# A change to a kernel

A Trainium2 kernel in raw Bass for eight cores. Each change is traced through the code before it is run; then its result is given, and at the end why.

## The inputs

From the reference program:

~~~python
D_MODEL = 1024
BATCH = 8
SEQ = 2048
DEPTH = 1
DEC_BATCH = 128
DEC_SEQ = 1
N_META = 16
CHUNK = 64
HA = 4
DKA = 128
DVA = 128
CONV_A = 4
C_A = 2 * HA * DKA + HA * DVA
HB = 4
DKB = 128
DVB = 256
GATE_RANK = 16
GLA_GATE_NORM = 16.0
D_FF = 2816
CONV_F = 3
EPS = 1e-6
PROJ_SIZES = [HA * DKA, HA * DKA, HA * DVA, HA * DVA, HA, HA,
              HB * DKB, HB * DKB, HB * DVB, HB * DVB, GATE_RANK, D_MODEL, D_MODEL]
D_IN = int(sum(PROJ_SIZES))
def setup_inputs(seed: int = 0) -> dict:
    key = jax.random.key(seed)
    ks = jax.random.split(key, 32)
    nrm = lambda k, s, sc: jax.random.normal(k, s, jnp.float32) * sc
    gain = lambda k, s: 1.0 + 0.01 * jax.random.normal(k, s, jnp.float32)
    dt = jnp.exp(jax.random.uniform(ks[10], (DEPTH, HA), jnp.float32) * (jnp.log(0.1) - jnp.log(1e-3)) + jnp.log(1e-3))
    return {
        'x_prompt': nrm(ks[0], (BATCH, SEQ, D_MODEL), 1.0),
        'x_sample': nrm(ks[1], (DEC_BATCH, DEC_SEQ, D_MODEL), 1.0),
        'state_delta': nrm(ks[2], (DEPTH, DEC_BATCH, HA, DKA, DVA), 0.1),
        'state_delta_conv': nrm(ks[3], (DEPTH, DEC_BATCH, CONV_A - 1, C_A), 1.0),
        'state_gla': nrm(ks[4], (DEPTH, DEC_BATCH, HB, DKB, DVB), 0.1),
        'state_ffn_conv': nrm(ks[5], (DEPTH, DEC_BATCH, CONV_F - 1, D_FF), 1.0),
        'meta_tokens': nrm(ks[6], (N_META, D_MODEL), 1.0),
        'norm_mix': gain(ks[7], (DEPTH, D_MODEL)),
        'w_in': nrm(ks[8], (DEPTH, D_MODEL, D_IN), D_MODEL ** -0.5),
        'w_conv_a': nrm(ks[9], (DEPTH, CONV_A, C_A), CONV_A ** -0.5),
        'a_log': jnp.log(jax.random.uniform(ks[11], (DEPTH, HA), jnp.float32, 1.0, 16.0)),
        'dt_bias': dt + jnp.log(-jnp.expm1(-dt)),
        'w_gk2': nrm(ks[12], (DEPTH, GATE_RANK, HB * DKB), GATE_RANK ** -0.5),
        'b_gk': nrm(ks[13], (DEPTH, HB * DKB), 0.1),
        'onorm_a': gain(ks[14], (DEPTH, DVA)),
        'onorm_b': gain(ks[15], (DEPTH, DVB)),
        'w_a_out': nrm(ks[16], (DEPTH, HA * DVA, D_MODEL), (HA * DVA) ** -0.5),
        'w_b_out': nrm(ks[17], (DEPTH, HB * DVB, D_MODEL), (HB * DVB) ** -0.5),
        'w_o': nrm(ks[18], (DEPTH, D_MODEL, D_MODEL), D_MODEL ** -0.5),
        'norm_ffn': gain(ks[19], (DEPTH, D_MODEL)),
        'w_ffn_in': nrm(ks[20], (DEPTH, D_MODEL, 2 * D_FF), D_MODEL ** -0.5),
        'w_conv_f': nrm(ks[21], (DEPTH, CONV_F, D_FF), CONV_F ** -0.5),
        'b_conv_f': nrm(ks[22], (DEPTH, D_FF), 0.01),
        'w_ffn_out': nrm(ks[23], (DEPTH, D_FF, D_MODEL), D_FF ** -0.5),
        'norm_final': gain(ks[24], (D_MODEL,)),
    }
~~~

## The kernel

This version passes the check below. Parts that the changes do not touch are left out, as marked.

~~~python
import numpy as np
import concourse.bass as bass
import concourse.mybir as mybir
from concourse.bass_utils import run_bass_kernel_spmd
from contextlib import ExitStack
F32 = mybir.dt.float32
BF16 = mybir.dt.bfloat16
AF = mybir.ActivationFunctionType
ALU = mybir.AluOpType
D = 1024
NPC = 2064
NT = 2080
DEC0 = 2064
TILES = [(0, 16)] + [(16 + 128 * i, 128) for i in range(16)] + [(2064, 16)]
# ... lines 15 to 25 left out
        self.top = SB_BASE
# ... lines 27 to 54 left out
IN_SHAPES = {
# ... lines 56 to 61 left out
    "c_ident": [128, 128], "c_tribd": [128, 128], "c_blk": [128, 128], "c_mbig": [128, 128], "c_mneg": [128, 128],
    "c_tris": [128, 128], "c_trisuf": [128, 128], "c_m01": [128, 128], "c_sel": [16, 2048],
}
OUT_SHAPES = {
    "y_p": [2048, D], "y_s": [16, D], "nd_p": [4, 128, 128], "ndc_p": [3, 1536], "ng_p": [4, 128, 256],
    "nfc_p": [2, DFF], "nd_s": [16, 4, 128, 128], "ndc_s": [16, 3, 1536], "ng_s": [16, 4, 128, 256], "nfc_s": [16, 2, DFF],
}
def build():
    nc = bass.Bass("TRN2", target_bir_lowering=False)
    I = {k: nc.dram_tensor(k, v, F32, kind="ExternalInput").ap() for k, v in IN_SHAPES.items()}
    O = {k: nc.dram_tensor(k, v, F32, kind="ExternalOutput").ap() for k, v in OUT_SHAPES.items()}
    pe, act, dve, pool, sp = nc.tensor, nc.scalar, nc.vector, nc.gpsimd, nc.sync
    st = ExitStack()
    with st:
        sb = SbAlloc(nc)
        PB = [st.enter_context(nc.psum_tensor("pb%d" % b, [128, 512], F32)) for b in range(8)]
        stage_sems, n_sem = [], [0]
        def sem(name):
            n_sem[0] += 1
            stage_sems.append(nc.alloc_semaphore(name="%s_%d" % (name, n_sem[0])))
            return stage_sems[-1]
        def stage_end():
            nc.all_engine_barrier()
            nc.clear_and_free_semaphores(stage_sems)
            stage_sems.clear()
            nc.all_engine_barrier()
        def pbf(b):
            return PB[b][:, :].bitcast(BF16)
# ... lines 90 to 93 left out
        def tr(out, in_, ident):
            return pe.transpose(out, in_, ident)
        def af(out, in_, func, **kw):
            return act.activation(out=out, in_=in_, func=func, **kw)
# ... lines 98 to 103 left out
        def stt(out, in0, scalar, in1, op0, op1):
            return dve.scalar_tensor_tensor(out=out, in0=in0, scalar=scalar, in1=in1, op0=op0, op1=op1)
        def bc(col, n):
            return col.unsqueeze(2).broadcast_to([col.shape[0], col.shape[1], n])
        def tiles_upto(c):
            return sum(1 for (a, m) in TILES if a < c)
        def w_in_blk(c0, ncol):
            return I["w_in"][:, c0:c0 + ncol].rearrange("(k p) n -> p k n", p=128)
        cn = {}
        ld_c = sem("ld_c")
        cnames = ["c_ident", "c_tribd", "c_blk", "c_mbig", "c_mneg", "c_tris", "c_trisuf", "c_m01"]
        for k in cnames:
            cn[k] = sb(k, [128, 128], F32)
        ident_f = cn["c_ident"]
        ident_b = sb("ident_b", [128, 128], BF16)
        ones_f = sb("ones_f", [128, 128], F32)
        eps_col = sb("eps_col", [128, 4], F32)
        vec = sb("vecs", [128, 16], F32)
        onA_bc = sb("onA_bc", [128, 128], F32)
        onB_bc = sb("onB_bc", [128, 256], F32)
        oncol = sb("oncol", [128, 4], F32)
        wcaT = sb("wcaT", [128, 12, 4], F32)
        m_x1 = sb.top
        hT = sb("hT", [128, 8, NT], BF16)
        oaT = sb("oaT", [128, 4, NT], BF16)
        m_ob = sb.top
        obT = sb("obT", [128, 8, NT], BF16)
        decqb = sb("decqb", [128, 8, 16], F32)
        m_lr = sb.top
        lrbT = sb("lrbT", [17, NT], F32)
        wgk = sb("wgk", [17, 512], F32)
# ... lines 135 to 158 stand in the diff
                i = tr(PB[0][:, cc * 4:cc * 4 + 4], wca_sb[0:4, cc * 128:(cc + 1) * 128], ident_f[0:4, 0:4])
            i.then_inc(p_wca, 1)
        def act_consts():
            act.wait_ge(ld_c, 16 * n_ld_c)
# ... lines 163 to 179 stand in the diff
            ld_nw, a_sq, a_ln, a_rs, a_ev = sem("ld_nw"), sem("a_sq"), sem("a_ln"), sem("a_rs"), sem("a_ev")
            d_hb, d_ev, p_tr = sem("d_hb"), sem("d_ev"), sem("p_tr")
            hb = [sb("hb%d" % i, [128, D], BF16) for i in range(2)]
            jk = sb("jk", [128, 2, D], BF16)
            nst = sb("nst", [128, 18, 4], F32)
            def sp_norm():
                sp.dma_start(out=wt[:, :], in_=wt_src).then_inc(ld_nw, 16)
                if x_src is None:
                    return
                for ti in range(18):
                    n = TILES[ti][1]
                    if ti >= 2:
                        sp.wait_ge(d_hb, ti - 1)
                    sp.dma_start(out=x_of(ti), in_=x_src(ti)).then_inc(x_in[ti % 2], 16)
            def act_norm():
                for ti in range(18):
                    c0, n = TILES[ti]
                    if x_src is not None:
                        act.wait_ge(x_in[ti % 2], 16 * (ti // 2 + 1))
                    if ti >= 2:
                        act.wait_ge(a_sq, ti - 1)
                    af(jk[0:n, ti % 2, :], x_of(ti), AF.Square, accum_out=nst[0:n, ti, 0:1])
                    af(nst[0:n, ti, 3:4], eps_col[0:n, 0:1], AF.Copy).then_inc(a_sq, 1)
                    act.wait_ge(a_sq, ti + 1)
                    af(nst[0:n, ti, 1:2], nst[0:n, ti, 0:1], AF.Ln, scale=1.0 / D, bias=eps_col[0:n, 0:1]).then_inc(a_ln, 1)
                    act.wait_ge(a_ln, ti + 1)
                    af(nst[0:n, ti, 2:3], nst[0:n, ti, 1:2], AF.Exp, scale=-0.5).then_inc(a_rs, 1)
# ... lines 207 to 209 left out
            def act_ev(ti):
                c0, n = TILES[ti]
                act.wait_ge(p_tr, ti + 1)
                af(dst[:, :, c0:c0 + n], pbf(1).rearrange("p (k c) -> p k c", k=8)[:, :, 0:n], AF.Copy).then_inc(a_ev, 1)
            def dve_norm():
                dve.wait_ge(ld_nw, 16)
                for ti in range(18):
                    c0, n = TILES[ti]
                    dve.wait_ge(a_rs, ti + 1)
                    if ti >= 2:
                        dve.wait_ge(p_tr, ti - 1)
                    stt(hb[ti % 2][0:n, :], x_of(ti), nst[0:n, ti, 2:3], wt[0:n, :], ALU.mult, ALU.mult).then_inc(d_hb, 1)
                    if ti % 2 == 1:
                        dve_ev(ti - 1)
            def dve_ev(ti):
                c0, n = TILES[ti]
                dve.wait_ge(p_tr, ti + 1)
                dve.tensor_copy(out=dst[:, :, c0:c0 + n], in_=pbf(0).rearrange("p (k c) -> p k c", k=8)[:, :, 0:n]).then_inc(d_ev, 1)
            def pe_norm():
                for ti in range(18):
                    n = TILES[ti][1]
                    bk = ti % 2
                    pe.wait_ge(d_hb, ti + 1)
                    if ti >= 2:
                        if bk:
                            pe.wait_ge(a_ev, ti // 2)
                        else:
                            pe.wait_ge(d_ev, ti // 2)
                    for kc in range(8):
                        i = tr(pbf(bk)[:, kc * 128:kc * 128 + n], hb[bk][0:n, kc * 128:(kc + 1) * 128], ident_b[0:n, 0:n])
                    i.then_inc(p_tr, 1)
            sp_norm()
            act_norm()
            dve_norm()
            pe_norm()
        def tile_src(ti):
            if ti == 0:
                return I["meta"][0:16, :]
# ... lines 248 to 259 stand in the diff
        def plan_jobs(parts):
            plan = []
            for n in parts:
                s = wnext[0] % 3
                wnext[0] += 1
                wcount[s] += 16 * n
                plan.append((s, wcount[s]))
            return plan
        def alloc_wsl():
            return [sb("wsl%d" % i, [128, 8, 512], BF16) for i in range(3)]
        kvT = sb("kvT", [128, 8, NT], BF16)
        def qkv(cc, cols):
            return oaT[:, cc, cols] if cc < 4 else kvT[:, cc - 4, cols]
        decq = sb("decq", [128, 12, 16], F32)
        bg_all = sb("bg_all", [128, 18, 8], F32)
        m_delta = sb.top
        lastpre = sb("lastpre", [128, 12, 3], F32)
# ... lines 277 to 282 stand in the diff
        sb.top = m_work
        cv = sb("cv", [128, NT], F32)
        m_work, sb.top = sb.top, m_ob
        sv = [sb("sv%d" % i, [128, NT], F32) for i in range(2)]
        sq = [sb("sq%d" % i, [128, NT], F32) for i in range(2)]
        sb.top = m_work
        rn = [sb("rn%d" % i, [128, 512], F32) for i in range(2)]
# ... lines 290 to 295 stand in the diff
        p_pre, a_pre, g_pre, g_set = sem("p_pre"), sem("a_pre"), sem("g_pre"), sem("g_set")
        d_cvs, d_cv, a_sv, a_sq2 = sem("d_cvs"), sem("d_cv"), sem("a_sv"), sem("a_sq2")
        p_ss, a_lns, a_rn, d_qk = sem("p_ss"), sem("a_lns"), sem("a_rn"), sem("d_qk")
        p_bg, d_bg, p_cvo, d_cvo = sem("p_bg"), sem("d_bg"), sem("p_cvo"), sem("d_cvo")
        def store(eng, out, in_):
            n_out[0] += 16
            return eng.dma_start(out=out, in_=in_).then_inc(st_out, 16)
        def sp_qkv():
            sp.dma_start(out=sdc_sb[:, :, :], in_=I["sdc"][:, :, :]).then_inc(ld_sdc, 16)
            sp.wait_ge(ld_sdc, 16)
            store(sp, O["ndc_s"][:, 0:2, :], sdc_sb[:, 1:3, :])
            sp.wait_ge(d_cvo, 3)
            store(sp, O["ndc_s"][:, 2, :], cvo)
            sp.wait_ge(d_cvo, 6)
            store(sp, O["ndc_p"][:, :], cvo2)
        def pool_qkv():
# ... lines 312 to 319 stand in the diff
                pool.tensor_copy(out=lastpre[:, cc, :], in_=p[:, NPC:3 + NPC])
                pool.tensor_copy(out=decpre[:, cc, :], in_=p[:, 3 + DEC0:3 + NT]).then_inc(g_pre, 1)
                if cc == 5:
                    pool.wait_ge(p_pre, 20)
                    pool.dma_start(out=wsl[wplan[3][0]][:, :, 0:8], in_=w_in_blk(BA, 8)).then_inc(wld[wplan[3][0]], 16)
        def pe_qkv():
            pe.wait_ge(ld_sdc, 16)
            for cc in range(12):
# ... lines 328 to 330 left out
                for r in range(3):
                    i = tr(PB[bk][:, r * 16:r * 16 + 16], sdc_sb[0:16, r, cc * 128:(cc + 1) * 128], ident_f[0:16, 0:16])
                i.then_inc(p_prev, 1)
            def proj(cc):
                slot, target = wplan[cc // 4]
                pe.wait_ge(wld[slot], target)
                for s, (c0, n) in enumerate(SLABS):
# ... lines 338 to 340 left out
                    for kc in range(8):
                        i = mm(PB[idx % 4][:, 0:n], wsl[slot][:, kc, (cc % 4) * 128:(cc % 4 + 1) * 128], hT[:, kc, c0:c0 + n], kc == 0, kc == 7)
# ... lines 343 to 357 left out
            slot, target = wplan[3]
            pe.wait_ge(wld[slot], target)
            for ti in range(18):
                c0, n = TILES[ti]
                for kc in range(8):
                    i = mm(PB[6][0:n, ti * 8:ti * 8 + 8], hT[:, kc, c0:c0 + n], wsl[slot][:, kc, 0:8], kc == 0, kc == 7)
            i.then_inc(p_bg, 1)
            pe.wait_ge(g_pre, 12)
            for cc in range(12):
                if cc % 4 == 0 and cc:
                    pe.wait_ge(d_cvo, cc // 4)
                i = tr(PB[7][0:16, (cc % 4) * 128:(cc % 4) * 128 + 128], decpre[:, cc, :], ident_f[:, :])
                if cc % 4 == 3:
                    i.then_inc(p_cvo, 1)
            for cc in range(12):
                if cc % 4 == 0:
                    pe.wait_ge(d_cvo, 3 + cc // 4)
                i = tr(PB[7][0:3, (cc % 4) * 128:(cc % 4) * 128 + 128], lastpre[:, cc, :], ident_f[:, :])
                if cc % 4 == 3:
                    i.then_inc(p_cvo, 1)
        def act_qkv():
            for cc in range(12):
                act.wait_ge(p_prev, cc + 1)
                af(prevT[:, cc, :, :].rearrange("p a b -> p (a b)"), PB[4 + cc % 2][:, 0:48], AF.Copy).then_inc(a_prev, 1)
            def ev_pre(cc):
                for s, (c0, n) in enumerate(SLABS):
# ... lines 384 to 390 left out
                    af(pre[cc % 2][:, 3 + c0:3 + c0 + n], PB[idx % 4][:, 0:n], AF.Copy).then_inc(a_pre, 1)
            def silu(cc):
# ... lines 393 to 402 left out
                af(sq[cc % 2][:, :], sv[cc % 2][:, :], AF.Square).then_inc(a_sq2, 1)
# ... lines 404 to 406 left out
            for cc in range(12):
                if cc + 2 < 12:
                    ev_pre(cc + 2)
                if cc < 8:
                    for s, (c0, n) in enumerate(SLABS):
# ... lines 412 to 415 left out
                        af(rn[r % 2][:, 0:n], PB[4 + r % 2][:, 0:n], AF.Ln, bias=eps_col[:, 0:1]).then_inc(a_lns, 1)
                        act.wait_ge(a_lns, r + 1)
                        if cc < 4:
                            af(rn[r % 2][:, 0:n], rn[r % 2][:, 0:n], AF.Exp, scale=-0.5, bias=eps_col[:, 1:2]).then_inc(a_rn, 1)
                        else:
                            af(rn[r % 2][:, 0:n], rn[r % 2][:, 0:n], AF.Exp, scale=-0.5).then_inc(a_rn, 1)
                if cc + 1 < 12:
                    silu(cc + 1)
        def dve_qkv():
            def conv(cc):
# ... lines 426 to 432 left out
                ts(cv[:, DEC0:NT], p[:, 3 + DEC0:3 + NT], wcaT[:, cc, 3:4], ALU.mult).then_inc(d_cvs, 1)
# ... lines 434 to 439 left out
            for cc in range(12):
                if cc + 1 < 12:
                    conv(cc + 1)
                if cc < 8:
                    for s, (c0, n) in enumerate(SLABS):
                        r = 5 * cc + s
                        dve.wait_ge(a_rn, r + 1)
                        tt(qkv(cc, slice(c0, c0 + n)), sv[cc % 2][:, c0:c0 + n], rn[r % 2][:, 0:n], ALU.mult).then_inc(d_qk, 1)
# ... lines 448 to 466 left out
        nc.all_engine_barrier()
        sb.top = m_delta
# ... lines 469 to 521 left out
        def act_scalars():
# ... lines 523 to 525 left out
            af(V(32, 36), V(32, 36), AF.Exp).then_inc(s_act, 1)
            act.wait_ge(s_act, 2)
            af(V(32, 36), V(32, 36), AF.Ln, bias=eps_col[:, 2:3]).then_inc(s_act, 1)
            act.wait_ge(s_dve, 3)
            af(V(20, 24), V(12, 16), AF.Exp).then_inc(s_act, 1)
            af(V(24, 28), V(32, 36), AF.Exp).then_inc(s_act, 1)
            act.wait_ge(s_dve, 5)
            af(scd[0:16, 20:24], scd[0:16, 8:12], AF.Exp).then_inc(s_act, 1)
# ... lines 534 to 566 left out
        def pe_scalars():
# ... lines 568 to 570 left out
            mm(PB[1][0:16, 256:260], cn["c_blk"][0:16, 0:16], gall[0:16, 0:4]).then_inc(s_pe, 1)
            pe.wait_ge(s_dve, 7)
            mm(PB[0][:, 0:192], ones_f[0:16, :], dX[0:16, :]).then_inc(s_pe, 1)
        def pool_delta():
            pool.memset(S[:, :, :].rearrange("p h c -> p (h c)"), 0.0)
            pool.memset(Sbf[:, :, :].rearrange("p h c -> p (h c)"), 0.0).then_inc(g_zero, 1)
            pool.dma_start(out=wfl[:, :, :], in_=w_in_blk(QB, 512)).then_inc(ld_fl, 16)
            pool.dma_start(out=wlr[:, :, :], in_=w_in_blk(LRB, 16)).then_inc(ld_lr, 16)
            pool.dma_start(out=wv0[:, :, :], in_=w_in_blk(VB, 512)).then_inc(ld_v0, 16)
            pool.memset(lrbT[:, :], 1.0).then_inc(g_lr, 1)
            hb = dbc[:, 0:64].rearrange("p (h b) -> p h b", h=4)
# ... lines 582 to 603 left out
            def P0_of(t):
# ... lines 605 to 608 left out
                pool.tensor_tensor(out=P[0][0:n, :, 0:n], in0=B[0][0:n, :, 0:n],
                                   in1=ident_b[0:n, 0:n].unsqueeze(1).broadcast_to([n, 4, n]), op=ALU.add).then_inc(g_P0, 1)
            def dec_state(b):
# ... lines 612 to 615 left out
                pool.tensor_tensor(out=Sn[s][:, :, :], in0=Sd[s][:, :, :], in1=bc(hb[:, :, b], 128), op=ALU.mult).then_inc(g_Sg, 1)
# ... lines 617 to 627 left out
            for step in range(-2, 17):
# ... lines 629 to 643 left out
                if step == 5:
                    pool.wait_ge(p_fl, 20)
                    pool.dma_start(out=wfl[:, :, :], in_=w_in_blk(KB, 512)).then_inc(ld_fl, 16)
        def sp_delta():
            sp.dma_start(out=wgk[0:16, :], in_=I["w_gk2"][:, :]).then_inc(ld_gk, 16)
            sp.dma_start(out=wgk[16:17, :], in_=I["b_gk"][0:1, :]).then_inc(ld_gk, 16)
            for b in range(16):
# ... lines 651 to 654 left out
                sp.dma_start(out=Sd[s][:, :, :], in_=I["sd"][b].rearrange("h k v -> k h v")).then_inc(ld_S[s], 16)
# ... lines 656 to 816 left out
        def pe_delta():
            pe_scalars()
            pe.wait_ge(s_dve, 9)
            for step in range(-2, 17):
                R, Q, F, b = step, step + 1, step + 2, step - 1
                rec, inv, first, dec = R >= 0, 0 <= Q < 17, F < 17, b >= 0
# ... lines 823 to 939 left out
        def act_fill(step, place):
# ... lines 941 to 946 left out
            if cc == 8:
                act.wait_ge(g_lr, 1)
                af(lrbT[0:16, c0:c0 + n], PB[7][0:16, 0:n], AF.Copy).then_inc(a_fl, 1)
# ... lines 950 to 952 left out
            af(obT[:, cc, c0:c0 + n], PB[7][:, 0:n], AF.Copy).then_inc(a_fl, 1)
        def act_delta():
            act_scalars()
            for step in range(-2, 17):
                R, Q, F, b = step, step + 1, step + 2, step - 1
                rec, inv, first, dec = R >= 0, 0 <= Q < 17, F < 17, b >= 0
# ... lines 959 to 991 left out
            af(fin[:, 64:128], PB[0][:, 64:128], AF.Ln, scale=1.0 / 128, bias=eps_col[:, 0:1]).then_inc(a_df, 1)
            act.wait_ge(a_df, 1)
            af(fin[:, 64:128], fin[:, 64:128], AF.Exp, scale=-0.5).then_inc(a_df, 1)
# ... lines 995 to 1047 left out
        def dve_S(t, ci):
# ... lines 1049 to 1053 left out
            for h in range(4):
                stt(S[:, h, :], S[:, h, :], col[t % 3][:, ci, h:h + 1], heads(5)[:, h, :], ALU.mult, ALU.add).then_inc(d_S, 1)
# ... lines 1056 to 1063 left out
        def dve_dec_err(b):
            dve.wait_ge(a_ks, b + 1)
            hb = dbc[:, 64:128].rearrange("p (h b) -> p h b", h=4)
            tt(derr[:, b, :], ksq[:, b, :, 1], hb[:, :, b], ALU.mult).then_inc(d_e1, 1)
# ... lines 1068 to 1074 left out
        def dve_delta():
# ... lines 1076 to 1078 left out
            for step in range(-2, 17):
                R, Q, F, b = step, step + 1, step + 2, step - 1
                rec, inv, first, dec = R >= 0, 0 <= Q < 17, F < 17, b >= 0
# ... lines 1082 to 1132 left out
            ts(oaT[:, :, DEC0:NT], hb4(odec[:, :]), oncol[:, 0:1], ALU.mult).then_inc(d_df, 1)
# ... lines 1134 to 1145 left out
        wld, wcount, st_out, n_out = [sem("wld%d" % i) for i in range(3)], [0, 0, 0], sem("st_out"), [0]
        sb.top = m_top
# ... lines 1148 to 1182 left out
        for step in range(-1, 17):
# ... lines 1184 to 1190 left out
        for step in range(-2, 17):
# ... lines 1192 to 1215 left out
        def sp_gla():
            for b in range(16):
# ... lines 1218 to 1221 left out
                sp.dma_start(out=Sg[s][:, :, :], in_=I["sg"][b].rearrange("h k v -> k h v")).then_inc(ld_G[s], 16)
# ... lines 1223 to 1229 left out
        def pool_gla():
            pool.dma_start(out=wv[1][:, :, :], in_=w_in_blk(VB + 512, 512)).then_inc(ld_v1, 16)
            pool.dma_start(out=wza[:, :, :], in_=w_in_blk(ZA, 512)).then_inc(ld_za, 16)
            pool.dma_start(out=wrb[:, :, :], in_=w_in_blk(RB, 1024)).then_inc(ld_rb, 16)
# ... lines 1234 to 1307 left out
        def pe_decv(b, half):
# ... lines 1309 to 1317 left out
            mm(PB[1][:, :], ident_b[0:16, b:b + 1].broadcast_to([16, 128]), vdec[0:16, half * 512:(half + 1) * 512]).then_inc(b_vb, 1)
# ... lines 1319 to 1328 left out
        def pe_fill(f):
# ... lines 1330 to 1333 left out
            if f[0] == "v":
# ... lines 1335 to 1337 left out
                for kc in range(8):
                    j = mm(bank[0:n, 0:512], hT[:, kc, c0:c0 + n], wv[f[2]][:, kc, :], kc == 0, kc == 7)
            else:
# ... lines 1341 to 1347 left out
                for kc in range(8):
                    j = mm(bank[:, 0:n], w[:, kc, cc * 128:(cc + 1) * 128], hT[:, kc, c0:c0 + n], kc == 0, kc == 7)
            j.then_inc(f_p, 1)
        def pe_gate(step, place):
            if (step, place) in gates_at:
                pe_fill(("g", gates_at[(step, place)]))
        def pe_gla():
# ... lines 1355 to 1357 left out
            for step in range(-2, 17):
                R, Q, F, b = step, step + 1, step + 2, step - 1
                rec, prep, first, dec = R >= 0, 0 <= Q < 17, F < 17, b >= 0
# ... lines 1361 to 1370 left out
                if rec:
                    pe_o(R)
                    pe_khv(R, 0)
                pe_gate(step, 0)
                if rec:
# ... lines 1376 to 1379 left out
                if prep:
                    pe_fill(("v", Q, 1))
                    pe_attn(Q)
                if dec:
                    pe_decv(b, 0)
# ... lines 1385 to 1393 stand in the diff
            pe.wait_ge(b_od, 16)
            mm(PB[0][:, 0:64], ones_f[:, :], gfin[:, 0, 0:64])
            for a in range(8):
                i = tr(pbf(1)[:, a * 16:(a + 1) * 16], vdec[0:16, a * 128:(a + 1) * 128], ident_b[0:16, 0:16])
            i.then_inc(b_pf, 1)
# ... lines 1399 to 1406 left out
        def act_lt(t):
# ... lines 1408 to 1412 left out
            af(lt[0:n, :], PB[0][0:n, 0:512], AF.Exp, scale=-1.0).then_inc(b_ez, 1)
            act.wait_ge(b_ez, t + 1)
            af(lt[0:n, :], lt[0:n, :], AF.Ln, bias=eps_col[0:n, 2:3]).then_inc(b_lt, 1)
        def act_sums(t):
# ... lines 1417 to 1423 left out
            af(eE[0:n, :], PB[0][0:n, 0:512], AF.Exp).then_inc(b_eE, 1)
            af(eB[:, :, 0:n], heads(2)[:, :, 0:n], AF.Exp, bias=eps_col[:, 1:2])
            af(eNB[:, :, 0:n], heads(2)[:, :, 0:n], AF.Exp, scale=-1.0)
            af(colb[t % 2][:, :], heads(2)[:, :, n - 1], AF.Exp).then_inc(b_eB, 1)
        def act_Sbb(t):
            act.wait_ge(b_S, 2 * t + 2)
            act.wait_ge(b_o, t + 1)
            af(Sbb[:, :, :], Sb[:, :, :], AF.Copy).then_inc(b_Sbb, 1)
        def act_norm_ob(t):
# ... lines 1433 to 1439 left out
            for h in range(4):
                af(jkb[0:n, h, :], PB[4 + h // 2][0:n, (h % 2) * 256:(h % 2) * 256 + 256], AF.Square, accum_out=w[0:n, h:h + 1])
            af(w[0:n, 12:13], eps_col[0:n, 0:1], AF.Copy).then_inc(b_ss, 1)
            act.wait_ge(b_ss, t + 1)
            af(w[0:n, 4:8], w[0:n, 0:4], AF.Ln, scale=1.0 / 256, bias=eps_col[0:n, 0:1]).then_inc(b_ol, 1)
            act.wait_ge(b_ol, t + 1)
            af(w[0:n, 8:12], w[0:n, 4:8], AF.Exp, scale=-0.5).then_inc(b_or, 1)
        def act_oTb(t):
            c0, n = TILES[t]
            act.wait_ge(b_ot, t + 1)
            af(obT[:, :, c0:c0 + n], pbf(6).rearrange("p (a c) -> p a c", a=8)[:, :, 0:n], AF.Copy).then_inc(b_oT, 1)
        def act_decq(b):
            act.wait_ge(b_qs, b + 1)
            af(odecb[:, :, b], PB[1][:, 0:8], AF.Copy).then_inc(b_od, 1)
        def act_v(t):
# ... lines 1455 to 1460 left out
            af(dst[0:n, 0:512], fill_bank(f)[0:n, 0:512], AF.Copy).then_inc(v_a, 1)
        def act_gate(i):
# ... lines 1463 to 1467 left out
            af(e, fill_bank(("g", i))[:, 0:n], AF.Exp, scale=-1.0).then_inc(f_e, 1)
            act.wait_ge(f_e, i + 1)
            af(e, e, AF.Ln, bias=eps_col[:, 2:3]).then_inc(f_l, 1)
            act.wait_ge(f_l, i + 1)
            af(e, e, AF.Exp, scale=-1.0).then_inc(f_s, 1)
        def act_gate_at(step, place):
            if (step, place) in gates_at:
                act_gate(gates_at[(step, place)])
        def act_gla():
            act.wait_ge(b_pd, 1)
            af(gdec[:, :], PB[1][:, 0:64], AF.Exp, scale=-1.0).then_inc(b_ad, 1)
            act.wait_ge(b_ad, 1)
            af(gdec[:, :], gdec[:, :], AF.Ln, bias=eps_col[:, 2:3]).then_inc(b_ad, 1)
            act.wait_ge(b_ad, 2)
            af(gdec[:, :], gdec[:, :], AF.Exp, scale=-1.0 / 16.0).then_inc(b_ad, 1)
            for step in range(-2, 17):
                R, Q, F, b = step, step + 1, step + 2, step - 1
                rec, prep, first, dec = R >= 0, 0 <= Q < 17, F < 17, b >= 0
# ... lines 1486 to 1492 left out
                if rec:
                    act_norm_ob(R)
                act_gate_at(step, 0)
                if first:
                    act_lt(F)
# ... lines 1498 to 1506 stand in the diff
            af(gfin[:, 1, 0:64], PB[0][:, 0:64], AF.Ln, scale=1.0 / 256, bias=eps_col[:, 0:1]).then_inc(b_ad, 1)
            act.wait_ge(b_ad, 4)
            af(gfin[:, 1, 0:64], gfin[:, 1, 0:64], AF.Exp, scale=-0.5).then_inc(b_ad, 1)
            for i in rest_units:
                act_gate(i)
        def dve_S_b(t, half):
# ... lines 1513 to 1517 left out
            for h in (2 * half, 2 * half + 1):
                i = stt(Sb[:, h, :], Sb[:, h, :], colb[t % 2][:, h:h + 1], PB[6][:, (h % 2) * 256:(h % 2) * 256 + 256], ALU.mult, ALU.add)
            i.then_inc(b_S, 1)
        def dve_khat(t):
# ... lines 1522 to 1525 left out
            tt(khat[t % 2][0:n, :], pbf(1)[0:n, 0:512], eE[0:n, :], ALU.mult).then_inc(b_kh, 1)
# ... lines 1527 to 1535 left out
        def dve_gat(t):
# ... lines 1537 to 1540 left out
            tt(gat[t % 2][0:n, :, 0:n], heads(2)[0:n, :, 0:n],
               cn["c_m01"][0:n, 0:n].unsqueeze(1).broadcast_to([n, 4, n]), ALU.mult).then_inc(b_atm, 1)
        def dve_onb(t):
            n = TILES[t][1]
            dve.wait_ge(b_or, t + 1)
            if t:
                dve.wait_ge(b_ot, t)
            for h in range(4):
                i = stt(onb[0:n, h, :], PB[4 + h // 2][0:n, (h % 2) * 256:(h % 2) * 256 + 256], gsc[0:n, t % 2, 8 + h:9 + h], onB_bc[0:n, :], ALU.mult, ALU.mult)
            i.then_inc(b_on, 1)
# ... lines 1551 to 1584 left out
        def dve_gla():
# ... lines 1586 to 1588 left out
            for step in range(-2, 17):
                R, Q, F, b = step, step + 1, step + 2, step - 1
                rec, prep, first, dec = R >= 0, 0 <= Q < 17, F < 17, b >= 0
# ... lines 1592 to 1596 left out
                    dve_qt(Q)
                if rec:
                    dve_S_b(R, 0)
                    dve_S_b(R, 1)
                dve_gate_at(step, 0)
# ... lines 1602 to 1611 stand in the diff
                dve_gate_at(step, 2)
            dve_gate_o(rest_units[0] - 1)
            hb4 = lambda t: t.rearrange("p (h b) -> p h b", h=4)
            o4 = odecb[:, :, :].rearrange("p (h a) b -> p h a b", h=4)
            f4 = gfin[:, 1, :].rearrange("p (h a b) -> p h a b", h=4, a=2)
# ... lines 1617 to 1620 left out
            tt(f4, pbf(1)[:, 0:128].rearrange("p (h a b) -> p h a b", h=4, a=2), gq[:, :, :].unsqueeze(2).broadcast_to([128, 4, 2, 16]), ALU.mult).then_inc(b_gq, 1)
# ... lines 1622 to 1628 left out
            for h in range(4):
                for half in range(2):
                    i = stt(obT[:, 2 * h + half, DEC0:NT], odecb[:, 2 * h + half, :], oncol[:, 1 + half:2 + half],
# ... lines 1632 to 1649 left out
        wld, wcount, st_out, n_out = [sem("wld%d" % i) for i in range(3)], [0, 0, 0], sem("st_out"), [0]
        sb.top = m_top
        mixT = sb("mixT", [128, 8, NT], BF16)
        m_mix = sb.top
# ... lines 1654 to 1661 left out
        def pool_mix():
            pool.dma_start(out=wa[:, :, :], in_=I["w_a_out"].rearrange("(k p) n -> p k n", p=128)).then_inc(ld_m[0], 16)
            pool.dma_start(out=wga[:, :, :], in_=w_in_blk(GA, 1024)).then_inc(ld_m[1], 16)
            pool.dma_start(out=wb[:, :, :], in_=I["w_b_out"].rearrange("(k p) n -> p k n", p=128)).then_inc(ld_m[2], 16)
            pool.dma_start(out=wgb[:, :, :], in_=w_in_blk(GB, 1024)).then_inc(ld_m[3], 16)
# ... lines 1667 to 1670 left out
        def pe_mix():
            for u, (oc, c0, n) in enumerate(units):
                b0 = 4 * (u % 2)
                ocs = slice(oc * 128, (oc + 1) * 128)
                for k, (w, src, nk) in enumerate(((wa, oaT, 4), (wga, hT, 8), (wb, obT, 8), (wgb, hT, 8))):
# ... lines 1676 to 1682 left out
                    for kc in range(nk):
# ... lines 1684 to 1709 left out
        nc.all_engine_barrier()
        sb.top = m_x1
        x1 = sb("x1", [128, 18, D], F32)
        m_x1end = sb.top
        sb.top = m_mix
# ... lines 1715 to 1717 left out
        def pool_out():
            pool.dma_start(out=wo[:, :, :], in_=I["w_o"].rearrange("(k p) n -> p k n", p=128)).then_inc(ld_o, 16)
        def sp_out():
            for ti in range(18):
                sp.dma_start(out=x1[0:TILES[ti][1], ti, :], in_=tile_src(ti)).then_inc(ld_x, 16)
# ... lines 1723 to 1744 left out
        nc.all_engine_barrier()
        sb.top = m_x1end
# ... lines 1747 to 1751 left out
        nc.all_engine_barrier()
        sb.top = m_h2
# ... lines 1754 to 1761 left out
        def sp_fprep():
            sp.dma_start(out=wcf_sb[0:3, :], in_=I["w_conv_f"][:, :]).then_inc(ld_f, 16)
            sp.dma_start(out=wcf_sb[3:4, :], in_=I["b_conv_f"][0:1, :]).then_inc(ld_f, 16)
            sp.dma_start(out=sfc_sb[:, :, :], in_=I["sfc"][:, :, :]).then_inc(ld_f, 16)
# ... lines 1766 to 1778 left out
        def act_fprep():
            for fc in range(NF):
                act.wait_ge(f_pp, fc + 1)
                af(prevF[:, fc, :, :].rearrange("p a b -> p (a b)"), PB[1 + fc % 2][:, 0:32], AF.Copy).then_inc(f_ap, 1)
# ... lines 1783 to 1790 left out
        nc.all_engine_barrier()
        sb.top = m_ffn
        wsl = alloc_wsl()
# ... lines 1794 to 1830 left out
        wplan, free_at = [], [0, 0, 0]
        before = []
# ... lines 1833 to 1840 left out
        def pool_ffn():
# ... lines 1842 to 1844 left out
            for ji, jb in enumerate(jobs):
# ... lines 1846 to 1848 left out
                if jb[0] == "p":
                    pool.dma_start(out=wsl[s][:, :, 0:256], in_=w_ffn_blk(256 * jb[1], 256)).then_inc(wld[s], 16)
                    pool.dma_start(out=wsl[s][:, :, 256:512], in_=w_ffn_blk(DFF + 256 * jb[1], 256)).then_inc(wld[s], 16)
                else:
                    _, g0, gn, half = jb
                    src = I["w_ffn_out"][g0 * 128:(g0 + gn) * 128, half * 512:(half + 1) * 512].rearrange("(k p) n -> p k n", p=128)
                    pool.dma_start(out=wsl[s][:, 0:gn, :], in_=src).then_inc(wld[s], 16)
        def pe_ffn():
            for i, (ji, it, s, rel, val) in enumerate(groups):
                slot, target = wplan[ji]
                if s == 0:
                    pe.wait_ge(wld[slot], target)
# ... lines 1861 to 1875 left out
        def act_ffn():
            def evict_u(fc):
# ... lines 1878 to 1881 left out
                for s, (c0, n) in enumerate(SLABS):
# ... lines 1883 to 1887 left out
                    af(preF[fc % 2][:, 2 + c0:2 + c0 + n], PB[i % NB][:, 0:n], AF.Copy).then_inc(f_pre, 1)
# ... lines 1889 to 1902 left out
            for ti in range(1, 18):
# ... lines 1904 to 1910 left out
                af(fst[0:n, ti, 3:4], eps_col[0:n, 0:1], AF.Copy).then_inc(f_sq, 1)
                act.wait_ge(f_sq, ti)
                af(fst[0:n, ti, 1:2], fst[0:n, ti, 0:1], AF.Ln, scale=1.0 / D, bias=eps_col[0:n, 0:1]).then_inc(f_ln, 1)
                act.wait_ge(f_ln, ti)
                af(fst[0:n, ti, 2:3], fst[0:n, ti, 1:2], AF.Exp, scale=-0.5).then_inc(f_rs, 1)
# ... lines 1916 to 1959 left out
        def dve_final(ti):
# ... lines 1961 to 1966 left out
            stt(preF[ti % 2][0:n, 0:D], x1[0:n, ti, :], fst[0:n, ti, 2:3], nfin[0:n, :], ALU.mult, ALU.mult).then_inc(f_y, 1)
        def sp_ffn():
            sp.dma_start(out=nfin[:, :], in_=I["norm_final"][0:1, :].partition_broadcast(128)).then_inc(ld_nf, 16)
            for ti in range(1, 18):
# ... lines 1971 to 1973 left out
                sp.dma_start(out=dst, in_=preF[ti % 2][0:n, 0:D]).then_inc(st_y[ti % 2], 16)
# ... lines 1975 to 1981 left out
        nc.all_engine_barrier()
        sb.top = m_ffn
# ... lines 1984 to 1986 left out
        def pe_tail():
            for fc in range(NF):
# ... lines 1989 to 1993 left out
                tr(PB[bk + 1][0:2, 0:128], lastF[:, fc, :], ident_f[:, :]).then_inc(t_p, 1)
# ... lines 1995 to 1998 left out
        def act_tail():
            for fc in range(NF):
                act.wait_ge(t_p, fc + 1)
                af(fo2[0:2, fc * 128:(fc + 1) * 128], PB[5 + 2 * (fc % 2)][0:2, 0:128], AF.Copy).then_inc(t_a, 1)
# ... lines 2003 to 2012 left out
        nc.all_engine_barrier()
# ... lines 2014 to 2029 left out
def kernel(**inp):
# ... lines 2031 to 2040 left out
    R = res.results
# ... lines 2042 to 2053 left out
~~~

## The check

Each version is built for the chip and then run in the instruction-level simulator with its race detector on. The run must end, and the outputs must be finite and agree with the reference within bounds. A version can fail by a data race, a semaphore race, a deadlock, NaN or inf, wrong values, a read of memory that it has not written, or a refusal by the build. The simulator fills memory that was never written with NaN and refuses most reads of bytes that still belong to an earlier tile. The race detector takes semaphore waits and drains, with what follows from them, as order. Queue order serves between TensorE's matmuls and transposes, except in the row-tile case below; on another engine it does not order a compute instruction's write after an earlier compute instruction's read, whatever the distance. It also counts as data races, when nothing orders them, two engines on one PSUM bank and 32-partition quadrant, reads included; two matmuls from different row tiles of one tiling mode into one bank and quadrant; and two Pool instructions in which different Q7 cores both read or both write the same 16 partitions, the cores being counted from each operand's start partition. A wait on an engine's compute instruction covers its earlier compute instructions. Most reads of SBUF or PSUM bytes last written under another tensor's name are refused, padding included.

## Change 1, to the kernel above

~~~diff
--- before.py
+++ after.py
@@ -135,24 +135,26 @@
         wv0 = sb("wv0", [128, 8, 512], BF16)
         m_top = sb.top
         wca_sb = sb("wca_sb", [4, 1536], F32)
-        n_ld_c = 15
+        n_ld_c = 14
+        ld_id, d_id, g_cst = sem("ld_id"), sem("d_id"), sem("g_cst")
         p_wca, d_ini, a_ini = sem("p_wca"), sem("d_ini"), sem("a_ini")
-        def sp_consts():
-            for k in cnames:
-                sp.dma_start(out=cn[k][:, :], in_=I[k][:, :]).then_inc(ld_c, 16)
-            sp.dma_start(out=vec[:, 0:4], in_=I["dt_bias"][0:1, :].partition_broadcast(128)).then_inc(ld_c, 16)
-            sp.dma_start(out=vec[:, 4:8], in_=I["a_log"][0:1, :].partition_broadcast(128)).then_inc(ld_c, 16)
-            sp.dma_start(out=wca_sb[:, :], in_=I["w_conv_a"][:, :]).then_inc(ld_c, 16)
-            sp.dma_start(out=onA_bc[:, :], in_=I["onorm_a"][0:1, :].partition_broadcast(128)).then_inc(ld_c, 16)
-            sp.dma_start(out=onB_bc[:, :], in_=I["onorm_b"][0:1, :].partition_broadcast(128)).then_inc(ld_c, 16)
+        def act_load_consts():
+            for k in cnames[1:]:
+                act.dma_start(out=cn[k][:, :], in_=I[k][:, :]).then_inc(ld_c, 16)
+            act.dma_start(out=vec[:, 0:4], in_=I["dt_bias"][0:1, :].partition_broadcast(128)).then_inc(ld_c, 16)
+            act.dma_start(out=vec[:, 4:8], in_=I["a_log"][0:1, :].partition_broadcast(128)).then_inc(ld_c, 16)
+            act.dma_start(out=wca_sb[:, :], in_=I["w_conv_a"][:, :]).then_inc(ld_c, 16)
+            act.dma_start(out=onA_bc[:, :], in_=I["onorm_a"][0:1, :].partition_broadcast(128)).then_inc(ld_c, 16)
+            act.dma_start(out=onB_bc[:, :], in_=I["onorm_b"][0:1, :].partition_broadcast(128)).then_inc(ld_c, 16)
             with nc.allow_non_contiguous_dma(reason="tiny column loads"):
-                sp.dma_start(out=oncol[:, 0:1], in_=I["onorm_a"].rearrange("o d -> d o")).then_inc(ld_c, 16)
-                sp.dma_start(out=oncol[:, 1:3], in_=I["onorm_b"].rearrange("o (c d) -> d (o c)", c=2)).then_inc(ld_c, 16)
+                act.dma_start(out=oncol[:, 0:1], in_=I["onorm_a"].rearrange("o d -> d o")).then_inc(ld_c, 16)
+                act.dma_start(out=oncol[:, 1:3], in_=I["onorm_b"].rearrange("o (c d) -> d (o c)", c=2)).then_inc(ld_c, 16)
         def pool_consts():
             pool.memset(ones_f[:, :], 1.0)
             pool.memset(eps_col[:, 0:1], EPS)
             pool.memset(eps_col[:, 1:2], float(np.log(128.0 ** -0.5)))
             pool.memset(eps_col[:, 2:3], 1.0)
+            pool.memset(nst[:, :, :].rearrange("p a b -> p (a b)"), 1.0).then_inc(g_cst, 1)
         def pe_consts():
             pe.wait_ge(ld_c, 16 * n_ld_c)
             for cc in range(12):
@@ -163,17 +165,10 @@
             af(vec[:, 4:8], vec[:, 4:8], AF.Exp).then_inc(a_ini, 1)
         def dve_consts():
             dve.wait_ge(ld_c, 16 * n_ld_c)
-            dve.tensor_copy(out=ident_b[:, :], in_=ident_f[:, :])
             dve.wait_ge(a_ini, 1)
             ts(vec[:, 4:8], vec[:, 4:8], -1.0, ALU.mult)
             dve.wait_ge(p_wca, 1)
             dve.tensor_copy(out=wcaT[:, :, :].rearrange("p a b -> p (a b)"), in_=PB[0][:, 0:48]).then_inc(d_ini, 1)
-        sp_consts()
-        pool_consts()
-        pe_consts()
-        act_consts()
-        dve_consts()
-        nc.all_engine_barrier()
         sb.top = m_top
         def norm_stage(dst, wt, wt_src, x_of, x_src):
             x_in = [sem("x_in%d" % i) for i in range(2)]
@@ -248,12 +243,6 @@
             if ti == 17:
                 return I["xs"][0:16, :]
             return I["xp"][128 * (ti - 1):128 * ti, :]
-        nw_bc = sb("nw_bc", [128, D], F32)
-        xst = [sb("xst%d" % i, [128, D], F32) for i in range(2)]
-        norm_stage( hT, nw_bc, I["norm_mix"][0:1, :].partition_broadcast(128),
-                   lambda ti: xst[ti % 2][0:TILES[ti][1], :], tile_src)
-        nc.all_engine_barrier()
-        sb.top = m_top
         wld = [sem("wld%d" % i) for i in range(3)]
         wcount = [0, 0, 0]
         wnext = [0]
@@ -277,6 +266,7 @@
         decpre = sb("decpre", [128, 12, 16], F32)
         prevT = sb("prevT", [128, 12, 3, 16], F32)
         wsl = alloc_wsl()
+        m_norm = sb.top
         m_work, sb.top = sb.top, m_lr
         pre = [sb("pre%d" % i, [128, 3 + NT], F32) for i in range(2)]
         assert sb.top <= m_top
@@ -290,6 +280,93 @@
         sdc_sb = sb("sdc_sb", [16, 3, 1536], F32)
         cvo, cvo2 = sdc_sb[0:16, 0, :], sdc_sb[0:3, 1, :]
         wplan = plan_jobs([1, 1, 1, 1])
+        def pool_w_qkv():
+            for g in range(3):
+                pool.dma_start(out=wsl[wplan[g][0]][:, :, :], in_=w_in_blk(g * 512, 512)).then_inc(wld[wplan[g][0]], 16)
+        sb.top = m_norm
+        NX = 6
+        nw_bc = sb("nw_bc", [128, D], F32)
+        xst = [sb("xst%d" % i, [128, D], F32) for i in range(NX)]
+        hb = [sb("hb%d" % i, [128, D], BF16) for i in range(3)]
+        jk = sb("jk", [128, 2, D], BF16)
+        nst = sb("nst", [128, 18, 4], F32)
+        x_in = [sem("x_in%d" % i) for i in range(NX)]
+        ld_nw, a_sq, a_ln, a_rs, a_ev = sem("ld_nw"), sem("a_sq"), sem("a_ln"), sem("a_rs"), sem("a_ev")
+        d_hb, d_ev, p_tr = sem("d_hb"), sem("d_ev"), sem("p_tr")
+        def sp_norm1():
+            for ti in range(18):
+                if ti == 2:
+                    sp.dma_start(out=ident_f[:, :], in_=I["c_ident"][:, :]).then_inc(ld_id, 16)
+                    sp.dma_start(out=nw_bc[:, :], in_=I["norm_mix"][0:1, :].partition_broadcast(128)).then_inc(ld_nw, 16)
+                if ti >= NX:
+                    sp.wait_ge(d_hb, ti - NX + 1)
+                sp.dma_start(out=xst[ti % NX][0:TILES[ti][1], :], in_=tile_src(ti)).then_inc(x_in[ti % NX], 16)
+        def n_ev(ti, of_act):
+            return sum(1 for t in range(ti + 1) if (t % 3 == 2) == of_act)
+        def ev_norm1(ti):
+            c0, n = TILES[ti]
+            src = pbf(ti % 4).rearrange("p (k c) -> p k c", k=8)[:, :, 0:n]
+            if ti % 3 == 2:
+                act.wait_ge(p_tr, ti + 1)
+                af(hT[:, :, c0:c0 + n], src, AF.Copy).then_inc(a_ev, 1)
+            else:
+                dve.wait_ge(p_tr, ti + 1)
+                dve.tensor_copy(out=hT[:, :, c0:c0 + n], in_=src).then_inc(d_ev, 1)
+        def act_norm1():
+            act.wait_ge(g_cst, 1)
+            for g in range(6):
+                for ti in range(3 * g, 3 * g + 3):
+                    n = TILES[ti][1]
+                    act.wait_ge(x_in[ti % NX], 16 * (ti // NX + 1))
+                    if ti >= 2:
+                        act.wait_ge(a_sq, ti - 1)
+                    af(jk[0:n, ti % 2, :], xst[ti % NX][0:n, :], AF.Square, accum_out=nst[0:n, ti, 0:1])
+                    af(nst[0:n, ti, 3:4], eps_col[0:n, 0:1], AF.Copy).then_inc(a_sq, 1)
+                act.wait_ge(a_sq, 3 * g + 3)
+                gs = slice(3 * g, 3 * g + 3)
+                af(nst[:, gs, 1:2], nst[:, gs, 0:1], AF.Ln, scale=1.0 / D, bias=eps_col[:, 0:1]).then_inc(a_ln, 1)
+                act.wait_ge(a_ln, g + 1)
+                af(nst[:, gs, 2:3], nst[:, gs, 1:2], AF.Exp, scale=-0.5).then_inc(a_rs, 1)
+                if g:
+                    ev_norm1(3 * g - 1)
+            ev_norm1(17)
+        def dve_norm1():
+            dve.wait_ge(ld_id, 16)
+            dve.tensor_copy(out=ident_b[:, :], in_=ident_f[:, :]).then_inc(d_id, 1)
+            dve.wait_ge(ld_nw, 16)
+            for ti in range(18):
+                n = TILES[ti][1]
+                if ti % 3 == 0:
+                    dve.wait_ge(a_rs, ti // 3 + 1)
+                if ti >= 3:
+                    dve.wait_ge(p_tr, ti - 2)
+                stt(hb[ti % 3][0:n, :], xst[ti % NX][0:n, :], nst[0:n, ti, 2:3], nw_bc[0:n, :], ALU.mult, ALU.mult).then_inc(d_hb, 1)
+                if ti >= 2 and (ti - 2) % 3 < 2:
+                    ev_norm1(ti - 2)
+            ev_norm1(16)
+        def pe_norm1():
+            pe.wait_ge(d_id, 1)
+            for ti in range(18):
+                n = TILES[ti][1]
+                pe.wait_ge(d_hb, ti + 1)
+                if ti >= 4:
+                    of_act = (ti - 4) % 3 == 2
+                    pe.wait_ge(a_ev if of_act else d_ev, n_ev(ti - 4, of_act))
+                for kc in range(8):
+                    i = tr(pbf(ti % 4)[:, kc * 128:kc * 128 + n], hb[ti % 3][0:n, kc * 128:(kc + 1) * 128], ident_b[0:n, 0:n])
+                i.then_inc(p_tr, 1)
+        sp_norm1()
+        pool_consts()
+        pool_w_qkv()
+        act_load_consts()
+        act_norm1()
+        dve_norm1()
+        pe_norm1()
+        pe_consts()
+        act_consts()
+        dve_consts()
+        nc.all_engine_barrier()
+        sb.top = m_top
         ld_sdc, st_out = sem("ld_sdc"), sem("st_out")
         n_out = [0]
         p_prev, a_prev = sem("p_prev"), sem("a_prev")
@@ -312,8 +389,6 @@
             for i in range(2):
                 pool.memset(pre[i][:, 0:3], 0.0)
             pool.memset(bg_all[:, :, :].rearrange("p a b -> p (a b)"), 0.0).then_inc(g_set, 1)
-            for g in range(3):
-                pool.dma_start(out=wsl[wplan[g][0]][:, :, :], in_=w_in_blk(g * 512, 512)).then_inc(wld[wplan[g][0]], 16)
             for cc in range(12):
                 p = pre[cc % 2]
                 pool.wait_ge(a_pre, 5 * cc + 5)
@@ -1385,9 +1460,9 @@
                 pe_gate(step, 1)
                 if dec:
                     pe_decv(b, 1)
-                pe_gate(step, 2)
                 if rec:
                     pe_oTb(R)
+                pe_gate(step, 2)
                 if dec:
                     pe_decq(b)
             pe.wait_ge(b_fi, 1)
@@ -1498,9 +1573,9 @@
                 if rec:
                     act_Sbb(R)
                 act_gate_at(step, 1)
-                act_gate_at(step, 2)
                 if rec:
                     act_oTb(R)
+                act_gate_at(step, 2)
                 if dec:
                     act_decq(b)
             act.wait_ge(b_pf, 2)
@@ -1602,10 +1677,10 @@
                 if prep:
                     dve_v(Q)
                     dve_gat(Q)
+                if rec:
+                    dve_onb(R)
                 if dec:
                     dve_decv(b, 0)
-                if rec:
-                    dve_onb(R)
                 dve_gate_at(step, 1)
                 if dec:
                     dve_decv(b, 1)
~~~

### Trace

1. The hunks in order.
- Hunk 1: `n_ld_c` goes from 15 to 14. Semaphores `ld_id`, `d_id`, `g_cst` are new. Constant loads move to the ACT queue without `c_ident`. A memset of `nst` ends `pool_consts` with `g_cst`.
- Hunk 2: the `ident_b` copy leaves `dve_consts`. The five constant calls and their barrier go.
- Hunk 3: the first `norm_stage` call, its buffers and its barrier go.
- Hunk 4: `m_norm` is marked after `wsl`.
- Hunk 5: a merged stage appears with six `xst`, three `hb`, `jk`, `nst`, PSUM banks 0 to 3, `pool_w_qkv`, and the constant tails after the norm.
- Hunk 6: the weight loads leave `pool_qkv`.
- Hunks 7 to 9: in the GLA stage, gate place 2 moves behind `pe_oTb` and `act_oTb`, and `dve_onb` moves ahead of `dve_decv(b, 0)`.

2. Load count. `cnames[1:]` gives 7, `vec` 2, `wca_sb` 1, the broadcasts 2, and `oncol` 2, so 14 in all. The wait is for 224, which only all fourteen full increments can meet. The count agrees.

3. Who writes the identity before its first read? SP loads `ident_f` at `ti == 2` with `ld_id`. DVE runs `dve.wait_ge(ld_id, 16)`, copies to `ident_b` and increments `d_id`. PE begins with `pe.wait_ge(d_id, 1)`. That orders both `ident_b` and, through DVE, the `ident_f` that `pe_consts` reads.

4. Placement. `wca_sb` sits at `m_top` (6144 bytes) and `kvT` is laid over it (33280 bytes). In the merged stage nothing writes `kvT`, and the norm buffers start at `m_norm`, above `wsl`. The weights that Pool loads into `wsl` therefore meet no live bytes. `cv`, `rn` and `sdc_sb` overlap the norm buffers, but they are used after the barrier.

5. Space, in bytes:
- constants through `wcaT`: 8·512 + 256 + 512 + 16 + 64 + 512 + 1024 + 16 + 192 = 6688
- `hT` 33280, `oaT` 16640, `obT` 33280, `decqb` 512
- `lrbT` 8320, `wgk` 2048, `wv0` 8192, which puts `m_top` at 108960
- `kvT` 33280, `decq` 768, `bg_all` 576, `lastpre` 144, `decpre` 768, `prevT` 2304, `wsl` 24576, which puts `m_norm` at 171376
- `nw_bc` 4096, `xst` 24576, `hb` 6144, `jk` 4096, `nst` 288: 39200

The total is 210576, plus `SB_BASE` and rounding. The Trainium skill's SBUF page gives about 208 KiB usable, which is 212992. About 2.4 KB remains. `SB_BASE` and the allocator's limit stand in left-out lines, so no refusal follows from the printed ones.

6. Statistics. Tiles 0 and 17 have 16 rows, while the grouped Ln covers `nst[:, gs, 0:1]` on 128 partitions. Does it read unwritten rows? The Pool memset fills `nst` with 1.0, and `act.wait_ge(g_cst, 1)` comes before the first Square. That wait also covers the earlier `eps_col` memsets. For g = 0, ACT waits `a_sq` at 3 before Ln, then `a_ln` at 1 before Exp. For g = 5 the values are 18 and 6. Each same-engine read after write has its wait.

7. `xst` reuse. Tile 6 goes to slot 0 after `d_hb` reaches 1, so the scaling of tile 0 is done. ACT's Square of tile 0 precedes it through `a_rs`. Tile 17 goes to slot 5 after `d_hb` 12, which is tile 11. `hb[ti % 3]` is rewritten after `p_tr` reaches `ti - 2`, which is the transposition of tile `ti - 3`. Both are ordered.

8. Could the merged loops stall?
- ACT at g = 1 publishes `a_rs` 2, then waits `p_tr` 3, which needs only tiles 0 to 2 scaled under `a_rs` 1.
- At g = 2 it needs x tiles 6 to 8, hence `d_hb` 3, and then `p_tr` 6. PE's tiles 4 and 5 need `d_ev` 1 and 2, the evictions that DVE does at ti = 2 and ti = 3.
- PE's tile 6 needs `a_ev` 1, given at g = 1.
- At g = 5, x tile 17 needs `d_hb` 12, which rests on `a_rs` 4.
- PE's tile 17 needs the eviction of tile 13: `n_ev(13, False)` = 14 − 4 = 10, and the tenth DVE eviction is tile 13, at ti = 15.

No cycle is found.

9. PSUM banks inside the loop. Tile t writes bank t % 4 after the eviction of tile t − 4, so banks 0 to 3 are guarded for t = 4 to 17. Tiles 14, 15, 16 and 17 are the last users of banks 2, 3, 0 and 1. No later loop trip waits for their evictions.

10. What touches those banks next before the barrier? PE's stream goes on with `pe_consts()`, whose lines are `pe.wait_ge(ld_c, 16 * n_ld_c)` and `i = tr(PB[0][:, cc * 4:cc * 4 + 4], ...)`. Bank 0 last held tile 16. Since 16 % 3 is 1, its reader is DVE: the closing `ev_norm1(16)`, which waits `p_tr` 17 and increments `d_ev` to 12.

Does PE wait for `d_ev` 12 anywhere? Its last `d_ev` wait is for 10, at tile 17. `ld_c` comes from ACT-issued loads and says nothing of DVE. PE's last `d_hb` wait, for 18, follows `stt` of tile 17, which DVE issues before evicting tiles 15 and 16. So nothing orders the `wca_sb` transposes after DVE's read of bank 0.

11. Extent. The twelve transposes write fp32 columns 0 to 47 of bank 0 on 128 partitions, which are bf16 columns 0 to 95 of tile 16's first chunk. These are the very bytes that DVE copies to `hT[:, 0, 1936:2064]`. In time, PE has only eight short transposes of tile 17 left after `d_hb` 18, while DVE must still do two full evictions. An overwrite ahead of the read is thus also likely. In the old code a barrier stood between the constants and the norm, with the constants first; both protections are gone. The Trainium skill's PSUM page also makes any overlap of PE and DVE on one bank and quadrant a collision.

12. Other tail work. `act_consts` follows the eviction of tile 17 and touches `vec` after 224. `dve_consts` follows `ev_norm1(16)` and reads PB[0] after `p_wca`. Their own accesses are ordered.

13. GLA hunks. PE now runs `pe_decv(b, 1)`, `pe_oTb`, gate 2, `pe_decq`; ACT runs gate 1, `act_oTb`, gate 2, `act_decq`. DVE gives `b_on` earlier than before, after `b_or`, which `act_norm_ob` publishes early in the step. PE and ACT keep one relative order, so no cycle shows. The fill-bank lines are left out.

14. Weighing. The unordered pair on bank 0, PE's `wca_sb` transposes against DVE's eviction of tile 16, exists on every schedule and comes in the first stage. Wrong values in `hT` would be its consequence, and the SBUF total is tight but unproven. The forecast is a data race on PSUM bank 0.

Verdict before the run: it fails with a data race (chance of passing: 4 in 100).

### Result

The version produced NaN or inf.

~~~text
NonfiniteError: pb0 has 9 nan elements, 0.006866455078125%
~~~

## Trying a fix

Step 10 found it. `pb0` is the bank: 9 of 131072 bf16 elements, DVE's full read of tile 16, is 0.006866 percent, and fp32 `wca_sb` words likely read as bf16 NaN. PE must wait for `d_ev` 12; that keeps the merged stage.

~~~diff
--- before.py
+++ after.py
@@ -158,4 +158,5 @@
         def pe_consts():
             pe.wait_ge(ld_c, 16 * n_ld_c)
+            pe.wait_ge(d_ev, n_ev(17, False))
             for cc in range(12):
                 i = tr(PB[0][:, cc * 4:cc * 4 + 4], wca_sb[0:4, cc * 128:(cc + 1) * 128], ident_f[0:4, 0:4])
~~~

`n_ev(17, False)` is 12, and the twelfth `d_ev` comes from `ev_norm1(16)`, so bank 0 is read before PE rewrites it. DVE issues that eviction before `dve_consts` waits for `p_wca`, and it needs only `p_tr` 17, so no cycle arises. No space is added. The remaining risk is a later fault hidden by this first stage, mainly in the reordered GLA lines whose bank guards are left out. Chance of passing: 87 in 100.

The patched version passed the check.

The run confirms that a PE wait for `d_ev` 12 clears the fault under the check; the patched version was not run on a chip. The patch cures the fault and gives up only the overlap of the `wca_sb` transposes with DVE's last evictions. The forecast's "it needs only `p_tr` 17" is false: in DVE's order `stt` of tile 17 comes first, behind `a_rs` 6. Still no cycle. The GLA hunks were not tested alone.

## Why change 1 failed

The deciding rule, from the Trainium skill's PSUM page: two engines on one bank and quadrant need a semaphore between them, and the failing version has none between DVE's `ev_norm1(16)` and PE's `wca_sb` transposes. In the starting kernel the constants ran first, and `nc.all_engine_barrier()` stood before `norm_stage`. A chip could be harmed, by lost data and, if the two overlap, a collision error (not run).

The trace in hindsight. Steps 9 to 11 found the place, and their semaphore counts hold. Step 14 failed: "Wrong values in `hT` would be its consequence", with a race forecast as the first report. The kind of wrong value was assumed. Step 11 already had the parts: fp32 columns 0 to 47 written, bf16 columns 0 to 95 read, and DVE two evictions behind. The low half of an fp32 weight is nearly arbitrary bits and decodes as a bf16 NaN about once in 256, so thousands of such halves make NaN nearly sure once the overwrite comes first.

Step 11 also overstates the extent: the twelve transposes cover 96 of the 128 columns, `hT[:, 0, 1936:2032]`.

Step 5's total recounts to 210576, and no build refusal was reported; the patched version keeps those allocations. The trace named no other fault.

To carry over. When a removed barrier puts two uses of one PSUM bank in a single stage, check that the later writer waits for the last tile's reader; where the two views differ in dtype, decode the overwritten bytes in the reader's dtype before choosing between wrong values and NaN.
